# A change to a kernel

A Trainium2 kernel in raw Bass. Each change is traced through the code before it is run; then its result is given, and at the end why.

## The inputs

From the reference program:

~~~python
D_MODEL = 1024
BATCH = 1
SEQ = 256
DEPTH = 2
CONV_CH = 512
N_HEADS = 8
HEAD_DIM = 64
ATTN_CH = N_HEADS * HEAD_DIM
D_MIX = CONV_CH + ATTN_CH
D_IN = 2 * CONV_CH + 3 * ATTN_CH
CONV_K = 31
GRID_W = 64
WIN_R = 8
WIN_C = 16
Q_CB = 16
N_CB = GRID_W // Q_CB
BAND_C = Q_CB + WIN_C
D_FF = 2816
N_EXPERTS = 8
TOP_K = 2
D_FF_EXPERT = 3584
MOE_BLK = 128
N_DENSE = (DEPTH + 1) // 2
N_MOE = DEPTH // 2
D_PLE = 256
LN_EPS = 1e-5
DEEPNORM_ALPHA = (2.0 * DEPTH) ** 0.25
DEEPNORM_BETA = (8.0 * DEPTH) ** -0.25
CTX_LEN = 256
ATT_HEADS = 8
ATT_KV_HEADS = 2
ATT_HEAD_DIM = 64
ATT_WIDTH = ATT_HEADS * ATT_HEAD_DIM
KV_WIDTH = ATT_KV_HEADS * ATT_HEAD_DIM
WINDOW = 128
BLOCK = 128
ROPE_BASE = 10000.0
M_HEADS = 4
M_HEAD_DIM = 128
M_WIDTH = M_HEADS * M_HEAD_DIM
CONV_K_2 = 5
CHUNK = 128
N_DIR = 2
MIX_WIDTH = ATT_WIDTH + M_WIDTH
EPS = 1e-6
IN_COLS = 2 * ATT_WIDTH + 2 * KV_WIDTH + 5 * M_WIDTH + 2 * N_DIR * M_HEADS
_drawn_inputs = setup_inputs
def setup_inputs(seed=0):
    out = dict(first_inputs(seed))
    for name, value in second_inputs(seed + 1).items():
        if name != "x":
            out[name + "_2"] = value
    return out
def setup_inputs(seed=0):
    import zlib
    import numpy as np
    out = dict(_drawn_inputs(seed))
    spreads = {}
    factors = {'b_in': 4.811,
     'conv_b': 4.771,
     'conv_ln_g': 8.0,
     'conv_ln_b': 8.0,
     'rpb': 8.0,
     'ple_gate_b': 8.0,
     'b_ada_2': 5.401,
     'norm_g_2': 8.0,
     'conv_b_2': 176.654,
     'sink_2': 8.0,
     'head_g_2': 8.0,
     'final_g_2': 23.657}
    for name, (base, spread) in spreads.items():
        noise = np.random.default_rng([zlib.crc32(name.encode()), seed]).standard_normal(out[name].shape)
        drawn = base * np.exp(spread * noise) if base else spread * noise
        out[name] = __import__('jax').numpy.asarray(drawn.astype(out[name].dtype))
    for name, factor in factors.items():
        out[name] = (out[name] * factor).astype(out[name].dtype)
    return out
~~~

## The kernel

This version passes the check below. Parts that the changes do not touch are left out, as marked.

~~~python
from contextlib import ExitStack
import numpy as np
import concourse.bass as bass
from concourse import mybir
F32 = mybir.dt.float32
ALU = mybir.AluOpType
ACT = mybir.ActivationFunctionType
AX = mybir.AxisListType
P = 128
T = 256
TT = T // P
D = 1024
KC = D // P
# ... lines 14 to 24 left out
EXPERTS = 8
# ... lines 26 to 36 left out
UC = 2048
GW = UC // KC
SLOTS = 6
GROUPS_DENSE = D_FF // GW
GROUPS_EXPERT = D_FFE // GW
UNITS_IN = 10
UNITS_ADA = 3 * D // GW
UNITS_OUT = D // GW
# ... lines 45 to 48 left out
CAP = 96
UNITS = MOE_START + EXPERTS * MOE_UNITS + DEPTH * (len(UNITS_IN2) + UNITS_OUT)
# ... lines 51 to 53 left out
class Columns:
    def __init__(self):
        self.at, self.n = {}, 0
    def add(self, name, n):
        self.at[name] = (self.n, n)
        self.n += n
    def __call__(self, name, j=0, n=1):
        a = self.at[name][0] + j
        return slice(a, a + n)
    def all(self, name):
        a, n = self.at[name]
        return slice(a, a + n)
def param_columns():
# ... lines 67 to 72 left out
                        ("b_ada", 3 * KC), ("norm_g", KC), ("conv_w2", 2 * M_HEADS * CONV_K2),
                        ("conv_b2", 2 * M_HEADS), ("gate_b", 4 * M_HEADS), ("sink", HEADS), ("head_g", M_HEADS)):
            c.add(f"{name}{l}", n)
    c.add("w_router", KC * EXPERTS)
    c.add("final_g", KC)
    c.add("cond", KC * 2)
# ... lines 79 to 89 stand in the diff
    with ExitStack() as ctx:
        def sb(name, shape):
            return ctx.enter_context(nc.sbuf_tensor(name, shape, F32))
        ring = sb("ring", [P, SLOTS, UC])
        par = sb("par", [P, PC.n])
        con = sb("con", [P, CN.n])
        xc = sb("xc", [P, KC, 2 * T])
        small = sb("small", [P, 640])
        crowded = ctx.enter_context(nc.sbuf_tensor("crowded", [P, EXPERTS], mybir.dt.int32))
# ... lines 99 to 101 left out
        def carver(space, limit):
            at = [0]
            def carve(*shape):
                n = int(np.prod(shape))
                v = space[:, at[0]:at[0] + n]
                at[0] += n
                assert at[0] <= limit, at[0]
                names = "abcd"[:len(shape)]
                if len(shape) > 1:
                    v = v.rearrange(f"p ({' '.join(names)}) -> p {' '.join(names)}",
                                    **{k: s for k, s in zip(names[1:], shape[1:])})
# ... lines 113 to 119 stand in the diff
        nsink = cut(DEPTH, HEADS)
        rmax, rsum, rinv = cut(4, 2), cut(4, 2), cut(4, 2)
        esink = cut(4, 1)
        logits, gexp, gate = cut(TT, 8), cut(TT, 8), cut(TT, 8)
        gmax, gsum = cut(TT, 8), cut(TT, 1)
        rank_t = cut(TT, 8)
        gi, gf, lf, labs = cut(4, 8), cut(4, 8), cut(4, 8), cut(4, 8)
        cut = carver(work, WORK)
        cen, sq = cut(KC, T), cut(KC, T)
        res, mix1, ple = cut(KC, T), cut(KC, T), cut(KC, T)
        h_tok = cut(TT, D)
        glu, conv_acc = cut(CC, T + 2 * PAD1), cut(CC, T)
        q1, k1, v1 = cut(CC, T), cut(CC, T), cut(TT, CONV_CH)
        relb = cut(TT, HEADS, T)
        prob1, pt1 = cut(3, TT, T), cut(2, TT, T)
        p_sb = cut(DEPTH, 2, T)
# ... lines 136 to 141 stand in the diff
        sel_gt = cut(T)
        xg, y_sb = cut(KC, CAP), cut(D)
        moe_silu_sb, moe_act_sb = cut(2, 2, CAP), cut(2, 2, CAP)
        slot_of, gate_c = cut(TT, EXPERTS + 1), cut(TT, EXPERTS + 1)
        gate_diag, gate_row = cut(TT, P), cut(T)
        counts = cut(8)
        cut = carver(work, WORK)
# ... lines 149 to 169 left out
        cut = carver(work[:, pre_at:pre_at + 8 * 2 * SEG2], 8 * 2 * SEG2)
        adiag, amask, decay = cut(8, P), cut(8, P), cut(8, P)
        num, inter_s = cut(M_HEADS, M_DH + 1), cut(M_HEADS, M_DH + 1)
        names = """weights_used inputs_loaded late_loaded rel_loaded rel_ready out_stored
            norm_src norm_centered norm_squared norm_std norm_scaled norm_out norm_out_a coef_out
            cond_ready cond_row prep_done glu_gate glu_out qk_out v_out mod_out conv_mixed
# ... lines 176 to 193 left out
        ident, ones, zeros = con[:, CN.all("ident")], con[:, CN.all("ones")], con[:, CN.all("zeros")]
# ... lines 195 to 198 left out
        def before(name):
# ... lines 200 to 226 left out
        def _(eng):
# ... lines 228 to 245 left out
            def mm(o, lhs, rhs, start, stop, **kw):
                ins = eng.matmul(o, lhs, rhs, start=start, stop=stop, **kw)
                if release[0]:
                    ins.then_inc(s["weights_used"], 1)
                    release[0] = False
                return ins
            def norm(name, src, chunks, n, centred=True, bank=0):
                k, base = normk(name), before(name)
                if centred:
                    o = fill(("mean", name), bank, (s["norm_centered"], base + chunks))
                    for c in range(chunks):
                        if k > 1:
                            eng.wait_ge(*source(name, c))
                        last = mm(o[:, 0:n], ones, src[:, c, 0:n], c == 0, c == chunks - 1)
# ... lines 260 to 262 left out
                for c in range(chunks):
                    eng.wait_ge(s["norm_squared"], base + c + 1)
                    last = mm(o[:, 0:n], ones, b[:, c, 0:n], c == 0, c == chunks - 1)
# ... lines 266 to 274 left out
            def features(w, col, o, src, n, kc=KC, wide=GW):
                for c in range(kc):
                    if kc == KC:
                        chunk_ready(c)
                    last = mm(o, w[:, c * wide + col:c * wide + col + P], src[:, c, 0:n], c == 0, c == kc - 1)
                return last
            def tokens(w, cols, o, src, tile):
                for c in range(KC):
                    last = mm(o, src[:, c, tile * P:tile * P + P], w[:, c * GW:c * GW + cols],
                              c == 0, c == KC - 1)
                return last
            def block1_projection(l):
# ... lines 287 to 296 left out
                    features(w, P, o[:, T:2 * T], xc, T).then_inc(bank_full[4 + j % 4], 1)
                for j in range(2):
                    w = next_unit()
                    o = fill(("v", l, j), 4 + j, (s["v_out"], 2 * l + j + 1))
                    tokens(w, GW, o[:, 0:T], xc, 0)
                    tokens(w, GW, o[:, T:2 * T], xc, 1).then_inc(bank_full[4 + j], 1)
# ... lines 303 to 322 stand in the diff
            def block1_attention(l, filler):
                eng.wait_ge(s["qk_out"], CC * (l + 1))
                eng.wait_ge(s["v_out"], 2 * (l + 1))
                for i in range(HEADS + 3):
                    next(filler, None)
                    if i < HEADS:
                        b, p0 = 2 + i % 2, DH * (i % 2)
                        o = fill(("s", l, i), b, (s["nbr_scored"], HEADS * l + i + 1))
                        for t in range(TT):
                            last = mm(o[:, t * T:(t + 1) * T], q1[p0:p0 + DH, i // 2, t * P:t * P + P],
                                      k1[p0:p0 + DH, i // 2, :], True, True)
                        last.then_inc(bank_full[b], 1)
                    if 2 <= i < HEADS + 2:
# ... lines 336 to 339 left out
                        for t in range(TT):
                            for kt in range(TT):
                                last = eng.transpose(o[:, kt * T + t * P:kt * T + t * P + P],
                                                     prob1[:, h % 3, t, kt * P:kt * P + P], ident)
                        last.then_inc(bank_full[b], 1)
                    if i >= 3:
# ... lines 346 to 349 left out
                        for kt in range(TT):
                            last = mm(o2[DH * (h % 2):DH * (h % 2) + DH, 0:T],
# ... lines 352 to 380 left out
            def router():
                o = fill(("logits",), 0, (s["logits_out"], 1))
                for t in range(TT):
                    for c in range(KC):
                        last = mm(o[:, t * 8:t * 8 + 8], xc[:, c, t * P:t * P + P],
                                  par[:, PC("w_router", c * EXPERTS, EXPERTS)], c == 0, c == KC - 1)
                last.then_inc(bank_full[0], 1)
            def places():
                eng.wait_ge(s["chosen_out"], 1)
                o = fill(("places",), 0, (s["places_out"], 1))
                mm(o[:, 0:8], con[:, CN.all("tri_f")], rank_t[:, 0, :], True, True)
                mm(o[:, 8:16], con[:, CN.all("tri_f")], rank_t[:, 1, :], True, False)
                mm(o[:, 8:16], ones, rank_t[:, 0, :], False, True)
                mm(o[:, 16:24], ones, rank_t[:, 0, :], True, False)
                mm(o[:, 16:24], ones, rank_t[:, 1, :], False, True).then_inc(bank_full[0], 1)
            def turn_tokens():
                for t in range(TT):
                    for half in range(2):
                        b = 2 * t + half
                        o = fill(("htok", t, half), b, (s["h_turned"], b + 1))
                        for c in range(4):
                            last = eng.transpose(o[:, c * P:c * P + P], xc[:, 4 * half + c, t * P:t * P + P], ident)
                        last.then_inc(bank_full[b], 1)
            def moe():
# ... lines 405 to 410 left out
                def gather(nxt):
                    eng.wait_ge(s["moe_sel"], nxt + 1)
                    for half in range(2):
                        for c in range(4):
                            for t in range(TT):
                                f = 4 * half + c
                                last = mm(ps[:, half, c * CAP:(c + 1) * CAP], h_tok[:, t, f * P:f * P + P],
                                          sel[:, t, :], t == 0, t == TT - 1)
                        last.then_inc(s["moe_gathered"], 1)
                def turn(nxt):
                    eng.wait_ge(s["moe_sel_g"], nxt + 1)
                    for t in range(TT):
                        eng.transpose(ps[0:CAP, 7, t * P:t * P + P], sel_g[:, t, :], ident)
                    mm(ps[:, 7, T:2 * T], ones, gate_diag.rearrange("p a b -> p (a b)"), True, True)\
# ... lines 425 to 440 left out
                def few_up(w, g, c, k):
                    at = (2 * c + k) * CAP
                    return features(w, c * P, ps[:, 6 + g % 2, at:at + CAP], xg, CAP)
                def few_down(w, g):
                    for c in range(2):
                        for half in range(2):
                            last = mm(ps[0:CAP, 4 + half, :], moe_act_sb[:, g % 2, c, :],
# ... lines 448 to 452 left out
                def all_down(w, g):
                    first, final = g == 0, g == G - 1
                    for c in range(2):
                        for o in range(KC):
                            last = mm(ps[:, o // 2, (o % 2) * T:(o % 2) * T + T],
# ... lines 458 to 463 left out
                with eng.Fori(0, EXPERTS) as it:
# ... lines 465 to 474 left out
                    with eng.Else():
# ... lines 476 to 482 left out
                        for c in range(KC):
                            ins = mm(ps[:, c // 2, (c % 2) * T:(c % 2) * T + T], y_sb[0:CAP, c * P:c * P + P],
# ... lines 485 to 488 left out
                unit_no[0] = ubase + EXPERTS * MOE_UNITS
                for b in range(8):
                    readers[b] = source("ln2_1", 0)
            def ffn():
                for b in range(4):
                    o = fill(("dense", "y", b), b, (s["res_added"], b + 1))
                    mm(o, zeros, con[:, 0:512], True, False)
# ... lines 496 to 499 left out
                for g in range(GROUPS_DENSE + 1):
# ... lines 501 to 511 left out
                    if g >= 1:
# ... lines 513 to 515 left out
                        for c in range(2):
                            for o in range(KC):
                                mm(ps[:, o // 2, (o % 2) * T:(o % 2) * T + T],
                                   w[:, c * D + o * P:c * D + o * P + P], a[:, c, :], False, False,
                                   skip_group_check=True)
                for b in range(4):
                    mm(ps[:, b, :], zeros, con[:, 0:512], False, True)\
# ... lines 523 to 525 left out
            def block2_projection(l):
# ... lines 527 to 539 left out
                for u in range(2):
                    w = next_unit()
                    for t in range(4):
                        o = fill(("mv", l, u, t), t, (s["mv_copied"], 8 * l + 4 * u + t + 1))
                        tokens(w, GW, o[:, 0:GW], xn, t).then_inc(bank_full[t], 1)
# ... lines 545 to 561 left out
                for u in range(2):
                    w = next_unit()
                    for t in range(q_tiles):
                        o = fill(("mo", l, u, t), t, (s["mos_out"], 8 * l + q_tiles * u + t + 1))
                        tokens(w, GW, o[:, 0:GW], xn, t).then_inc(bank_full[t], 1)
                for c in range(CC + 1):
# ... lines 568 to 571 left out
                    mm(o[:, 0:T], con[:, CN.all("rot")], src, True, True).then_inc(bank_full[b], 1)
            def mlstm(l):
                eng.wait_ge(s["lf_out"], l + 1)
                o = fill(("cum", l), 0, (s["cum_out"], l + 1))
                mm(o[:, 0:16], con[:, CN.all("tri_f")], lf[:, :, 0:4], True, True)
                mm(o[:, 16:32], con[:, CN.all("tri_b")], lf[:, :, 4:8], True, True)
                mm(o[:, 32:64], ones, lf[:, :, :].rearrange("p a b -> p (a b)"), True, True)\
# ... lines 579 to 581 left out
                for j in range(4):
                    k = step_no(l, j)
                    eng.wait_ge(s["adiag_out"], k)
                    for half in range(2):
                        o = fill(("arow", l, j, half), 2 + half, (s["decay_masked"], k))
                        mm(o, ones, adiag[:, 4 * half:4 * half + 4, :].rearrange("p a b -> p (a b)"), True, True)\
# ... lines 588 to 591 left out
                    for d in range(2):
# ... lines 593 to 596 left out
                        if rows:
                            o = fill(("sc", l, j, d), 0, (s["qk_weighted"], g))
                            for h in range(M_HEADS):
                                last = mm(o[:, h * P:h * P + P], cqk[:, h, tok], cqk[:, M_HEADS + h, tok], True, True)
                            last.then_inc(bank_full[0], 1)
                        o = fill(("kt", l, j, d), 1, (s["keys_weighted"], g))
                        for h in range(M_HEADS):
                            last = eng.transpose(o[:, h * P:h * P + P], cqk[:, M_HEADS + h, tok], ident)
                        last.then_inc(bank_full[1], 1)
                        if rows:
                            eng.wait_ge(s["state_out"], max(g + l - 1, 9 * l + 1))
                            for half in range(2):
                                o = fill(("inter", l, j, d, half), 2 + half, (s["inter_scaled"], g))
                                for h in range(2):
                                    last = mm(o[:, h * 129:h * 129 + 129], cqk[:, 2 * half + h, tok],
# ... lines 612 to 615 left out
                        if rows:
                            eng.wait_ge(s["qk_weighted"], g)
                            o = fill(("wt", l, j, d), 0, (s["qk_turned"], g))
                            for h in range(M_HEADS):
                                last = eng.transpose(o[:, h * P:h * P + P], wqk[:, h, :], ident)
# ... lines 621 to 623 left out
                        if rows:
                            eng.wait_ge(s["qk_turned"], g)
                            for half in range(2):
                                o = fill(("intra", l, j, d, half), 2 + half, (s["mh_out"], g))
                                for h in range(2):
                                    last = mm(o[:, h * 129:h * 129 + 129], wqk_t[:, 2 * half + h, :],
# ... lines 630 to 632 left out
                        for half in range(2):
                            o = fill(("ds", l, j, d, half), half, (s["state_out"], g + l + 1))
                            for h in range(2):
                                last = mm(o[:, h * 129:h * 129 + 129], kw[:, 2 * half + h, :],
# ... lines 637 to 640 left out
            def mlstm_turn(l):
                eng.wait_ge(s["mh_normed"], l + 1)
                for t in range(4 if l == 0 else 2):
                    o = fill(("mt", l, t), t, (s["mh_mixed"], 4 * l + t + 1))
                    for h in range(M_HEADS):
                        last = eng.transpose(o[:, h * P:h * P + P], hs[:, t, h * P:h * P + P], ident)
                    last.then_inc(bank_full[t], 1)
            def block2_attention(l):
# ... lines 649 to 651 left out
                for n in range(len(items) + ATT_LAG):
                    if n < len(items):
# ... lines 654 to 659 left out
                        mm(o[:, cols], aq[p0:p0 + DH, i, qt * P:qt * P + P], ak[p0:p0 + DH, keys], True, True)\
                            .then_inc(bank_full[b], 1)
                    if 3 <= n < len(items) + 3:
# ... lines 663 to 667 left out
                        o = fill(("at",) + item, b, (s["att_turned"], k))
                        for kt in range(kts):
                            last = eng.transpose(o[:, kt * P:kt * P + P], prob2[:, k % 4, kt * P:kt * P + P], ident)
                        last.then_inc(bank_full[b], 1)
                    if 4 <= n < len(items) + 4:
# ... lines 673 to 678 left out
                        for kt in range(kts):
                            vt = kt if qt < TT else TT + kt
                            last = mm(o2[DH * half:DH * half + DH, qt * P:qt * P + P],
# ... lines 682 to 686 left out
            def out_half(l, w, c, o, half):
                n = 2 * T if l == 0 else T
                for k in range(CC * half, CC * half + CC):
                    last = mm(o[:, 0:n], w[:, k * GW + (c % 2) * P:k * GW + (c % 2) * P + P], mix2[:, k, 0:n],
# ... lines 691 to 754 left out
        def _(eng):
            eng.dma_start(con[:, 0:CN.early], consts[:, 0:CN.early]).then_inc(s["inputs_loaded"], 16)
            eng.dma_start(xc[:, :, 0:T], x_t).then_inc(s["inputs_loaded"], 16)
            eng.dma_start(par[:, :], params).then_inc(s["inputs_loaded"], 16)
# ... lines 759 to 772 left out
        def _(eng):
            eng.wait_ge(s["late_loaded"], 16 * N_LATE)
            for l in range(DEPTH):
# ... lines 776 to 782 left out
                for t in range(TT):
                    mask = con[:, CN("nbr_mask", t * T, T)].unsqueeze(1).broadcast_to([P, HEADS, T])
                    eng.tensor_tensor(relb[:, t], relb[:, t], mask, ALU.add).then_inc(s["rel_ready"], 1)
        @block.scalar
        def _(eng):
            def norm(name, chunks, n, centred=True, src=None):
                k, base = normk(name), before(name)
# ... lines 790 to 795 left out
                        to, a = sq2, src
                    eng.activation(to[:, c, 0:n], a[:, c, 0:n], ACT.Square).then_inc(s["norm_squared"], 1)
                o, eps = (std1, "eps5") if centred else (std2, "eps6")
                v = tile(eng, "var", name)
                eng.activation(o[:, 0:n], v[:, 0:n], ACT.Sqrt, bias=con[:, CN(eps)], scale=1.0 / (chunks * P))\
                    .then_inc(s["norm_std"], 1)
# ... lines 802 to 808 stand in the diff
                for c in range(KC):
                    eng.wait_ge(s["norm_scaled"], before(f"rms{l}") + c + 1)
                    v = xn[:, c, T:2 * T]
                    eng.activation(v, v, ACT.Identity, bias=mod[:, l, c, 1:2], scale=coef[:, c, 1:2])\
                        .then_inc(s["norm_out_a"], 1)
            def block1_projection(l):
                for j in range(CC):
# ... lines 816 to 818 left out
                    eng.activation(sig_sb[:, j % 2, :], o[:, T:2 * T], ACT.Sigmoid, bias=par[:, PC(f"b_g{l}", j)])\
                        .then_inc(s["glu_gate"], 1)
                for j in range(CC):
                    o = tile(eng, "qk", l, j)
                    eng.activation(q1[:, j, :], o[:, 0:T], ACT.Identity, bias=bq_s[:, l, j:j + 1], scale=DH ** -0.5)
                    eng.activation(k1[:, j, :], o[:, T:2 * T], ACT.Identity, bias=par[:, PC(f"b_k{l}", j)])\
                        .then_inc(s["qk_out"], 1)
            def conv_silu(l):
                for j in range(CC):
                    eng.wait_ge(s["norm_scaled"], before(f"conv{l}") + j + 1)
                    eng.activation(mix1[:, j, :], cen[:, j, :], ACT.Silu, bias=par[:, PC(f"conv_ln_b{l}", j)],
                                   scale=par[:, PC(f"conv_ln_g{l}", j)]).then_inc(s["conv_mixed"], 1)
            def block1_attention(l, filler):
                for i in range(HEADS + 4):
                    next(filler, None)
                    if 3 <= i < HEADS + 3:
                        o = tile(eng, "pt", l, i - 3)
                        eng.activation(pt1[:, (i - 3) % 2].rearrange("p a b -> p (a b)"), o, ACT.Copy)\
# ... lines 837 to 844 left out
                    if i >= 5 and i % 2 == 1:
                        h2 = (i - 5) // 2
                        o = tile(eng, "o", l, h2)
                        eng.activation(mix1[:, CC + h2, :], o[:, 0:T], ACT.Copy).then_inc(s["nbr_out"], 1)
            def block1_out(l):
                for c in range(KC):
                    o = tile(eng, "mix", l, c)
                    eng.activation(sq[:, c, :], o[:, 0:T], ACT.Identity, bias=par[:, PC(f"b_out{l}", c)])\
                        .then_inc(s["mix_biased"], 1)
            def ple_products(l):
                for c in range(4):
                    o = tile(eng, "ple", l, c)
                    eng.activation(ple[:, 2 * c:2 * c + 2, :].rearrange("p a b -> p (a b)"), o, ACT.Copy)\
                        .then_inc(s["ple_copied"], 1)
                for c in range(KC):
# ... lines 860 to 862 left out
                    eng.activation(sig_sb[:, c % 2, :], o[:, 0:T], ACT.Sigmoid,
                                   bias=par[:, PC(f"ple_gate_b{l}", c)]).then_inc(s["ple_gate"], 1)
# ... lines 865 to 867 left out
            def tokens_copy():
                for t in range(TT):
                    for half in range(2):
                        o = tile(eng, "htok", t, half)
                        eng.activation(h_tok[:, t, half * 512:half * 512 + 512], o, ACT.Copy).then_inc(s["h_turned"], 1)
            def moe():
                G = GROUPS_EXPERT
                def gathered(nxt):
                    eng.wait_ge(s["moe_gathered"], nxt * 2 + 1)
                    eng.activation(xg[:, 0:4, :].rearrange("p a b -> p (a b)"), ps[:, 0, 0:4 * CAP], ACT.Copy)\
                        .then_inc(s["moe_xg_a"], 1)
                def gates_turned(nxt):
                    eng.wait_ge(s["moe_turned"], nxt + 1)
                    eng.activation(sel_gt[0:CAP, :], ps[0:CAP, 7, 0:T], ACT.Copy)
                    eng.activation(gate_row, ps[:, 7, T:2 * T], ACT.Copy).then_inc(s["moe_gates_turned"], 1)
# ... lines 883 to 885 left out
                with eng.Fori(0, EXPERTS) as it:
                    is_crowded = eng.value_load(crowded[0:1, bass.ds(it, 1)], min_val=0, max_val=1)
                    with eng.If(is_crowded != 0):
                        for g in range(G):
                            b = 4 + 2 * (g % 2)
                            eng.wait_ge(s["moe_h"], it * G + (g + 1))
                            eng.activation(silu_sb[:, g % 2], ps[:, b:b + 2, 0:T], ACT.Silu).then_inc(s["moe_silu"], 1)
                        eng.sem_inc(s["moe_y_a"], 1)
                    with eng.Else():
                        for g in range(G):
                            h = ps[:, 6 + g % 2, 0:4 * CAP].rearrange("p (c k n) -> p c k n", c=2, k=2)
                            eng.wait_ge(s["moe_h"], it * G + (g + 1))
                            eng.activation(moe_silu_sb[:, g % 2], h[:, :, 0, :], ACT.Silu).then_inc(s["moe_silu"], 1)
                        eng.wait_ge(s["moe_y"], it + 1)
                        eng.activation(y_sb[0:CAP, 0:512], ps[0:CAP, 4, :], ACT.Copy).then_inc(s["moe_y_a"], 1)
                    gathered(it + 1)
                    gates_turned(it + 1)
            def ffn():
                for g in range(GROUPS_DENSE):
                    for c in range(2):
                        b = 4 + 2 * (g % 2) + c
                        eng.wait_ge(bank_full[b], before_ffn[b] + g // 2 + 1)
                        eng.activation(silu_sb[:, g % 2, c, :], ps[:, b, 0:T], ACT.Silu).then_inc(s["ffn_silu"], 1)
            def block2_projection(l):
# ... lines 910 to 913 left out
                for c in range(2 * M_HEADS):
                    o = tile(eng, "pre", l, c)
                    sg = segs if c < M_HEADS else 2
                    eng.activation(pre[:, c, 0:sg, PAD2:PAD2 + T],
                                   o[:, 0:sg * T].rearrange("p (a b) -> p a b", b=T), ACT.Copy)\
                        .then_inc(s["pre_copied"], 1)
                for u in range(2):
                    for t in range(4):
                        o = tile(eng, "mv", l, u, t)
                        eng.activation(mv[:, t, 2 * u:2 * u + 2, 0:M_DH],
                                       o[:, 0:GW].rearrange("p (a b) -> p a b", b=M_DH), ACT.Copy)\
                            .then_inc(s["mv_copied"], 1)
                for c in range(CC + 1):
                    o = tile(eng, "aqk", l, c)
                    if c < CC:
                        eng.activation(aq[:, c, 0:n_q], o[:, 0:n_q], ACT.Copy, scale=DH ** -0.5)\
                            .then_inc(s["aqk_copied"], 1)
                    else:
                        eng.activation(ak, o, ACT.Copy).then_inc(s["aqk_copied"], 1)
                for c in range(CC):
                    o = tile(eng, "az", l, c)
                    eng.activation(azs[:, c, 0:n_q], o[:, 0:n_q], ACT.Silu).then_inc(s["azs_out"], 1)
                for c in range(M_HEADS):
                    o = tile(eng, "mz", l, c)
                    eng.activation(mzs[:, c, 0:n_q], o[:, 0:n_q], ACT.Silu).then_inc(s["mzs_out"], 1)
                for c in range(2 * M_HEADS):
                    eng.wait_ge(s["conv2_acc"], 8 * l + c + 1)
                    n = n_q if c < M_HEADS else 2 * T
                    eng.activation(cqk[:, c, 0:n], cqk[:, c, 0:n], ACT.Silu, bias=par[:, PC(f"conv_b2{l}", c)])\
                        .then_inc(s["cqk_out"], 1)
                for u in range(2):
                    for t in range(q_tiles):
                        o = tile(eng, "mo", l, u, t)
                        eng.activation(mos[:, t, u * GW:(u + 1) * GW], o[:, 0:GW], ACT.Sigmoid)\
                            .then_inc(s["mos_out"], 1)
            def mlstm(l):
# ... lines 950 to 952 left out
                eng.activation(labs, labs, ACT.Ln, bias=con[:, CN("one")]).then_inc(s["lf_ln"], 1)
                for j in range(4):
# ... lines 955 to 966 left out
                    for d in range(2):
# ... lines 968 to 971 left out
                        if rows:
                            if g > 1:
                                eng.wait_ge(s["mh_out"], g - 1)
                            for half in range(2):
                                o = tile(eng, "inter", l, j, d, half)
                                for h in range(2):
                                    n = 2 * half + h
                                    ins = eng.activation(inter_s[:, n, :], o[:, h * 129:h * 129 + 129], ACT.Copy,
# ... lines 980 to 985 left out
                        if rows:
                            o = tile(eng, "wt", l, j, d)
                            eng.activation(wqk_t.rearrange("p a b -> p (a b)"), o, ACT.Copy).then_inc(s["qk_turned"], 1)
# ... lines 989 to 995 left out
            def mlstm_std(l):
# ... lines 997 to 999 left out
                eng.activation(rms_i[:, 0:n], rms_s[:, 0:n], ACT.Sqrt, bias=con[:, CN("eps6")], scale=1.0 / M_DH)\
                    .then_inc(s["mh_std"], 1)
            def block2_attention(l):
                items = att_items(l)
                for n in range(len(items) + ATT_LAG):
                    if 4 <= n < len(items) + 4:
# ... lines 1006 to 1008 left out
                        o = tile(eng, "at", *item)
                        eng.activation(pt2[:, k % 2, 0:w], o[:, 0:w], ACT.Copy).then_inc(s["att_turned"], 1)
                    if n < len(items):
# ... lines 1012 to 1016 left out
                        eng.activation(esink[:, k % 4, :], par[:, PC(f"sink{l}", h)], ACT.Exp,
                                       bias=rmax[:, k % 4, 0:1])
                        eng.activation(prob2[:, k % 4, 0:w], prob2[:, k % 4, 0:w], ACT.Exp,
                                       bias=rmax[:, k % 4, 0:1], accum_out=rsum[:, k % 4, 0:1])\
                            .then_inc(s["att_exp"], 1)
                    yield
            eng.wait_ge(s["inputs_loaded"], 16 * N_INPUTS)
# ... lines 1024 to 1032 stand in the diff
                for _ in range(3):
                    next(filler)
                norm(f"conv{l}", CC, T)
                conv_silu(l)
                block1_attention(l, filler)
                for _ in filler:
# ... lines 1039 to 1058 left out
        def _(eng):
# ... lines 1060 to 1066 left out
            def norm(name, src, chunks, n, gain, centred=True, dst=None):
                k, base = normk(name), before(name)
# ... lines 1069 to 1087 left out
            def layer_gain(g, b, dst):
                def f(c, a):
                    return eng.tensor_scalar(dst[:, c, 0:T], a[:, c, 0:T], par[:, PC(g, c)], par[:, PC(b, c)],
                                             ALU.mult, ALU.add)
                return f
            def block1_projection(l):
                for j in range(CC):
                    o = tile(eng, "glu", l, j)
                    eng.wait_ge(s["glu_gate"], CC * l + j + 1)
                    eng.scalar_tensor_tensor(out=glu[:, j, PAD1:PAD1 + T], in0=o[:, 0:T],
                                             scalar=par[:, PC(f"b_a{l}", j)], in1=sig_sb[:, j % 2, :],
                                             op0=ALU.add, op1=ALU.mult).then_inc(s["glu_out"], 1)
            def conv(l):
                eng.wait_ge(s["glu_out"], CC * (l + 1))
                first = order[0]
                for tap in range(CONV_K):
                    for j in range(CC):
                        w = par[:, PC(f"conv_w{l}", j * CONV_K + tap)]
# ... lines 1106 to 1108 left out
                        if tap == 0:
                            ins = eng.tensor_scalar(conv_acc[:, j, :], src, w, par[:, PC(f"conv_b{l}", j)],
# ... lines 1111 to 1121 left out
            def values(l):
                for j in range(2):
                    o = tile(eng, "v", l, j)
                    bias = rows(par[:, PC(f"b_v{l}", j * GW, GW)], TT)
                    eng.tensor_tensor(v1[:, :, j * GW:(j + 1) * GW], o.rearrange("p (a b) -> p a b", b=GW), bias,
                                      ALU.add).then_inc(s["v_out"], 1)
            def conditions(l):
                o = tile(eng, "mod", l)
                m = mod[:, l]
                bias = par[:, PC.all(f"b_ada{l}")].unsqueeze(2).broadcast_to([P, 3 * KC, 2])
# ... lines 1132 to 1160 left out
            def routing():
# ... lines 1162 to 1168 left out
                before = con[:, CN.all("before")].rearrange("p (a b) -> p a b", b=8)
                for t in range(TT):
# ... lines 1171 to 1176 left out
                    link(eng.tensor_tensor(ge, ge, before, ALU.mult))
# ... lines 1178 to 1199 left out
            def moe():
# ... lines 1201 to 1205 left out
                def select(e):
                    place = slot_of[:, :, bass.ds(e, 1)].broadcast_to([P, TT, CAP])
                    gates = gate_c[:, :, bass.ds(e, 1)]
                    eng.tensor_tensor(sel, rows(con[:, CN.all("slot")], TT), place, ALU.is_equal)\
                        .then_inc(s["moe_sel"], 1)
                    eng.tensor_tensor(gate_diag, rows(ident, TT), gates.broadcast_to([P, TT, P]), ALU.mult)
# ... lines 1212 to 1219 left out
                with eng.Fori(0, EXPERTS) as it:
# ... lines 1221 to 1256 left out
                eng.wait_ge(s["moe_added"], 4 * EXPERTS + 4)
# ... lines 1258 to 1285 left out
            def coefficients(l):
                g = par[:, PC.all(f"norm_g{l}")].unsqueeze(2).broadcast_to([P, KC, 2])
# ... lines 1288 to 1296 left out
            def gates2(l):
                for t in range(4):
                    o = tile(eng, "vg", l, t)
                    eng.tensor_copy(vtok[:, t, :], o[:, 0:P])
                    gb = PC(f"gate_b{l}", 0, 8), PC(f"gate_b{l}", 8, 8)
                    eng.tensor_tensor(gi[:, t, :], o[:, P:P + 8], par[:, gb[0]], ALU.add)
                    eng.tensor_tensor(gf[:, t, :], o[:, P + 8:P + 16], par[:, gb[1]], ALU.add).then_inc(s["vg_out"], 1)
# ... lines 1304 to 1306 left out
            def conv2(l):
                for c2 in range(0, 2 * M_HEADS, 2):
                    sg = 1 if l == 1 and c2 < M_HEADS else 2
                    eng.wait_ge(s["pre_copied"], 8 * l + c2 + 2)
                    for tap in range(CONV_K2):
                        for c in (c2, c2 + 1):
                            w = par[:, PC(f"conv_w2{l}", c * CONV_K2 + tap)]
# ... lines 1314 to 1328 left out
            def rope(l):
                for c in range(CC + 1):
                    o = tile(eng, "rope", l, c)
                    v = aq[:, c, 0:T] if c < CC else ak[:, 0:T]
                    link(eng.tensor_tensor(rope_t, o[:, 0:T], con[:, CN.all("sin")], ALU.mult))
                    link(eng.tensor_tensor(v, v, con[:, CN.all("cos")], ALU.mult))
                    eng.tensor_tensor(v, v, rope_t, ALU.add).then_inc(s["rope_out"], 1)
                    eng.wait_ge(s["rope_out"], 5 * l + c + 1)
            def mlstm(l):
# ... lines 1338 to 1351 left out
                def diagonals(j):
                    for d in range(2):
                        n = slice(4 * d, 4 * d + 4)
                        ins = eng.tensor_tensor(adiag[:, n, :], rows(ident, 4),
# ... lines 1356 to 1359 left out
                for j in range(4):
# ... lines 1361 to 1368 left out
                    for d in range(2):
                        n = slice(4 * d, 4 * d + 4)
                        ins = eng.tensor_tensor(amask[:, n, :], arow[:, n, :],
                                                rows(con[:, CN.all("mask_b" if d else "mask_f")], 4), ALU.add)
# ... lines 1373 to 1450 left out
            def mlstm_post(l):
# ... lines 1452 to 1466 left out
                for t in range(tiles):
                    o = tile(eng, "mt", l, t)
                    for h in range(M_HEADS):
                        ins = eng.scalar_tensor_tensor(out=mix2[:, CC + h, t * P:t * P + P], in0=o[:, h * P:h * P + P],
                                                       scalar=par[:, PC(f"head_g{l}", h)],
                                                       in1=mzs[:, h, t * P:t * P + P], op0=ALU.mult, op1=ALU.mult)
                    ins.then_inc(s["mh_mixed"], 1)
            def block2_attention(l):
# ... lines 1475 to 1478 left out
                for n in range(len(items) + ATT_LAG):
# ... lines 1480 to 1488 left out
                    if n < len(items):
# ... lines 1490 to 1494 left out
                        if n >= 4:
                            tile(eng, "at", *items[n - 4])
                        pr = prob2[:, k % 4, 0:w]
                        if qt < TT:
                            eng.tensor_tensor(pr, o, con[:, CN("win_mask", qt * 2 * T, 2 * T)], ALU.add)\
# ... lines 1500 to 1517 left out
                        ins = eng.scalar_tensor_tensor(out=v, in0=o[:, e * T:(e + 1) * T],
                                                       scalar=mod[:, l, 2 * KC + c, e:e + 1], in1=v,
                                                       op0=ALU.mult, op1=ALU.add)
                    ins.then_inc(s["x_added"], 1)
                eng.wait_ge(s["x_added"], KC * (l + 1))
            eng.wait_ge(s["inputs_loaded"], 16 * N_INPUTS)
# ... lines 1524 to 1529 stand in the diff
            norm("in", xc, KC, T, layer_gain("ln_in_g", "ln_in_b", xc))
            for l in range(DEPTH):
                block1_projection(l)
                conv(l)
                values(l)
# ... lines 1535 to 1560 left out
            norm("final", xc, KC, T,
                 lambda c, a: eng.tensor_scalar(cen[:, c, :], cen[:, c, :], par[:, PC("final_g", c)], None, ALU.mult),
                 centred=False, dst=cen)
def weight_units(a):
    units = np.zeros((UNITS, P, UC), np.float32)
# ... lines 1566 to 1572 left out
    def whole(w):
        for c in range(0, w.shape[1], GW):
            columns(w, [(c, c + GW)])
    def ffn(w1, w3, w2):
        groups = w1.shape[1] // GW
        for g in range(groups + 1):
            if g < groups:
                columns(w1, [(g * GW, (g + 1) * GW)])
                columns(w3, [(g * GW, (g + 1) * GW)])
            if g:
                put(w2[(g - 1) * GW:g * GW], None)
    for l in range(DEPTH):
# ... lines 1585 to 1590 left out
        for j in range(2):
            columns(w, [(q0 + 1024 + j * GW, q0 + 1024 + (j + 1) * GW)])
# ... lines 1593 to 1598 left out
        else:
            for e in range(EXPERTS):
                ffn(a["moe_w1"][0, e], a["moe_w3"][0, e], a["moe_w2"][0, e])
    A = 512
    at = dict(aq=0, ak=A, av=A + 128, az=A + 256, mq=2 * A + 256, mk=3 * A + 256, mv=4 * A + 256, mo=5 * A + 256,
# ... lines 1604 to 1606 left out
    for l in range(DEPTH):
        w = a["w_in_2"][l]
        seen = {}
        for name in UNITS_IN2:
            u = seen.get(name, 0)
            seen[name] = u + 1
            if name == "vg":
                columns(w, [(at["av"], at["av"] + P), (at["mi"], at["mi"] + 16)])
            elif name == "ak":
                columns(w, [(at["ak"], at["ak"] + P)])
            elif name in ("aq", "az"):
                columns(w, pairs(at[name], 2 * u) + pairs(at[name], 2 * u + 1))
            else:
                columns(w, [(at[name] + u * GW, at[name] + (u + 1) * GW)])
# ... lines 1621 to 1625 left out
def param_tile(a):
    t = np.zeros((P, PC.n), np.float32)
    def col(name, v):
        t[:, PC.all(name)] = v.reshape(-1, P).T
    def row(name, v):
        t[:, PC.all(name)] = v.reshape(1, -1)
    col("ln_in_g", a["ln_in_g"]), col("ln_in_b", a["ln_in_b"])
    for l in range(DEPTH):
# ... lines 1634 to 1637 left out
        t[:, PC.all(f"conv_w{l}")] = a["conv_w"][l].reshape(CONV_K, CC, P).transpose(2, 1, 0).reshape(P, -1)
        t[:, PC.all(f"conv_w2{l}")] = a["conv_w_2"][l].reshape(CONV_K2, 8, P).transpose(2, 1, 0).reshape(P, -1)
# ... lines 1640 to 1644 left out
    t[:, PC.all("w_router")] = a["w_router"][0].reshape(KC, P, EXPERTS).transpose(1, 0, 2).reshape(P, -1)
    col("final_g", a["final_g_2"])
    t[:, PC.all("cond")] = np.stack([a["c_2"].reshape(-1), a["c_ctx_2"].reshape(-1)]).reshape(2, KC, P)\
        .transpose(2, 1, 0).reshape(P, -1)
    return t
def const_tile():
    t = np.zeros((P, CN.n), np.float32)
    i = np.arange(P)
    t[:, CN.all("ident")] = np.eye(P)
    t[:, CN.all("ones")] = 1
    t[:, CN.all("tri_f")] = i[:, None] <= i[None, :]
    t[:, CN.all("tri_b")] = i[:, None] >= i[None, :]
    t[:, CN.all("mask_f")] = np.where(i[None, :] <= i[:, None], 0, NEG)
    t[:, CN.all("mask_b")] = np.where(i[None, :] >= i[:, None], 0, NEG)
    rot = np.zeros((P, P), np.float32)
# ... lines 1660 to 1664 left out
    t[:, CN.all("rot")] = rot
# ... lines 1666 to 1668 left out
    for m in i:
        ang = (row if m % DH < 32 else col) * inv[m % 16]
        t[m, CN.all("cos")], t[m, CN.all("sin")] = np.cos(ang), np.sin(ang)
    win = np.zeros((P, TT, 2 * T), np.float32)
    nbr = np.zeros((P, TT, T), np.float32)
    kc = np.arange(T) % GRID_W
    for qt in range(TT):
        q = qt * P + i
        win[:, qt, 0:T] = np.where(np.abs(q[:, None] - tok[None, :]) <= WINDOW, 0, NEG)
        w0 = np.clip(q % GRID_W - WIN_C // 2, 0, GRID_W - WIN_C)
# ... lines 1679 to 1684 stand in the diff
    t[:, CN.all("eps5")], t[:, CN.all("eps6")], t[:, CN.all("one")] = 1e-5, 1e-6, 1
    return t
def relative_rows(rpb):
    out = np.zeros((DEPTH, GRID_W, HEADS, 2 * ROWS - 1, GRID_W), np.float32)
    for c in range(GRID_W):
        lo, hi = max(0, c - 15), min(GRID_W, c + 16)
# ... lines 1691 to 1714 left out
~~~

## The check

Each version is built for the chip and then run in the instruction-level simulator with its race detector on. The run must end, and the outputs must be finite and agree with the reference within bounds. A version can fail by a data race, a semaphore race, a deadlock, NaN or inf, wrong values, a read of memory that it has not written, or a refusal by the build. The simulator fills memory that was never written with NaN and refuses most reads of bytes that still belong to an earlier tile.

## Change 1, to the kernel above

~~~diff
--- before.py
+++ after.py
@@ -79,11 +79,11 @@
     return c
 def const_columns():
     c = Columns()
-    for name, n in (("ones", P), ("ident", P), ("zeros", P), ("tri_f", P), ("eps5", 1), ("eps6", 1), ("one", 1),
+    for name, n in (("ones", P), ("ident", P), ("zeros", P), ("tri_f", P), ("eps5", 1), ("eps6", 1), ("one", 1), ("fold", 2),
                     ("tri_b", P), ("mask_f", P), ("mask_b", P), ("rot", P), ("cos", T), ("sin", T), ("win_mask", TT * 2 * T), ("slot", CAP),
                     ("nbr_mask", TT * T), ("before", EXPERTS * EXPERTS)):
         c.add(name, n)
-    c.early = c.at["eps5"][0] + 3
+    c.early = c.at["eps5"][0] + 5
     return c
 PC, CN = param_columns(), const_columns()
 def build(nc, weights, params, consts, x_t, ctx_t, p_t, rel, out):
@@ -113,7 +113,6 @@
                 return v
             return carve
         cut = carver(small, 640)
-        cond_s = cut(KC * 2)
         mod = cut(DEPTH, 3 * KC, 2)
         coef = cut(KC, 2)
         bq_s = cut(DEPTH, CC)
@@ -136,6 +135,7 @@
         act_sb, silu_sb = cut(2, 2, T), cut(2, 2, T)
         cond_row = cut(2, T)
         std1, rstd1, sig_sb = cut(T), cut(T), cut(2, T)
+        cond_s = cut(KC, 32)
         gcmp, geq = (act_sb[:, i, 0, 0:TT * 64].rearrange("p (a b) -> p a b", b=64) for i in range(2))
         cut = carver(relb.rearrange("p a b c -> p (a b c)"), TT * HEADS * T)
         sel, sel_g = cut(TT, CAP), cut(TT, CAP)
@@ -303,20 +303,21 @@
             def conditions(l):
                 eng.wait_ge(s["cond_ready"], 1)
                 mod_t = fill(("mod", l), 0, (s["mod_out"], l + 1))
-                cond = cond_s.rearrange("p (c e) -> p c e", e=2)
                 for u in range(UNITS_ADA + 1):
                     if u < UNITS_ADA:
                         w = next_unit()
                         o = fill(("row", l, u), 1, (s["cond_row"], UNITS_ADA * l + u + 1))
                         for c in range(KC):
-                            last = mm(o[0:2, 0:GW], cond[:, c, :], w[:, c * GW:(c + 1) * GW], c == 0, c == KC - 1)
+                            at = 32 * (c % 4)
+                            last = mm(o[at:at + 32, 0:GW], cond_s[:, c, :], w[:, c * GW:(c + 1) * GW],
+                                      c < 4, c >= KC - 4)
                         last.then_inc(bank_full[1], 1)
                     if u >= 1:
                         eng.wait_ge(s["cond_row"], UNITS_ADA * l + u)
                         for half in range(2):
                             at = 2 * (2 * (u - 1) + half)
-                            last = eng.transpose(mod_t[:, at:at + 2], cond_row[0:2, (u - 1) % 2, half * P:half * P + P],
-                                                 ident[0:2, 0:2])
+                            last = mm(mod_t[:, at:at + 2], cond_row[:, (u - 1) % 2, half * P:half * P + P],
+                                      con[:, CN.all("fold")], True, True)
                     if u == UNITS_ADA:
                         last.then_inc(bank_full[0], 1)
                     yield
@@ -802,7 +803,7 @@
             def conditions(l):
                 for u in range(UNITS_ADA):
                     o = tile(eng, "row", l, u)
-                    eng.activation(cond_row[0:2, u % 2, :], o[0:2, 0:GW], ACT.Copy).then_inc(s["cond_row"], 1)
+                    eng.activation(cond_row[:, u % 2, :], o[:, 0:GW], ACT.Copy).then_inc(s["cond_row"], 1)
                     yield
             def modulate(l):
                 eng.wait_ge(s["coef_out"], l + 1)
@@ -1024,9 +1025,10 @@
             eng.dma_start(con[:, CN.early:], consts[:, CN.early:]).then_inc(s["late_loaded"], 16)
             eng.dma_start(p_sb, p_t).then_inc(s["late_loaded"], 16)
             eng.dma_start(xc[:, :, T:2 * T], ctx_t).then_inc(s["late_loaded"], 16)
-            eng.activation(cond_s, par[:, PC.all("cond")], ACT.Silu).then_inc(s["cond_ready"], 1)
+            eng.wait_ge(s["prep_done"], 1)
+            eng.activation(cond_s[:, :, 0:2], par[:, PC.all("cond")].rearrange("p (c e) -> p c e", e=2), ACT.Silu)\
+                .then_inc(s["cond_ready"], 1)
             norm("in", KC, T)
-            eng.wait_ge(s["prep_done"], 1)
             for l in range(DEPTH):
                 block1_projection(l)
                 filler = conditions(l)
@@ -1524,6 +1526,7 @@
             for l in range(DEPTH):
                 eng.tensor_scalar(bq_s[:, l, :], par[:, PC.all(f"b_q{l}")], DH ** -0.5, None, ALU.mult)
                 eng.tensor_scalar(nsink[:, l, :], par[:, PC.all(f"sink{l}")], -1.0, None, ALU.mult)
+            eng.memset(cond_s, 0.0)
             eng.memset(glu[:, :, 0:PAD1], 0.0)
             eng.memset(glu[:, :, PAD1 + T:], 0.0).then_inc(s["prep_done"], 1)
             eng.wait_ge(s["prep_done"], 1)
@@ -1679,6 +1682,8 @@
         nbr[:, qt] = np.where((kc[None, :] >= w0[:, None]) & (kc[None, :] < w0[:, None] + WIN_C), 0, NEG)
     t[:, CN.all("win_mask")] = win.reshape(P, -1)
     t[:, CN.all("nbr_mask")] = nbr.reshape(P, -1)
+    for e in range(2):
+        t[e::32, CN("fold", e)] = 1
     t[:, CN.all("slot")] = np.arange(CAP)[None, :]
     e = np.arange(EXPERTS)
     t[:, CN.all("before")] = (e[None, :] < e[:, None]).reshape(1, -1)
~~~

### Trace

1. The diff in its order.
 - `const_columns`: adds `("fold", 2)` after `one`; `c.early` becomes `eps5 + 5`.
 - `small`: loses `cond_s` (16 words).
 - `work`, first layout: gains `cond_s = cut(KC, 32)` after `sig_sb`.
 - TensorE `conditions`: row products go to four 32-partition strips of bank 1; the two transposes become one product with `fold` into bank 0.
 - ScalarE `conditions`: copies all 128 partitions of the row.
 - ScalarE start: `prep_done` wait moves up before the Silu; the Silu writes `cond_s[:, :, 0:2]`.
 - VectorE start: `memset(cond_s, 0.0)`.
 - `const_tile`: fills `fold`.

2. Constants. The order is eps5, eps6, one, fold(2), so from eps5 the early part needs 1+1+1+2 = 5 columns, which is what `c.early` says. `dma_start(con[:, 0:CN.early], ...)` carries fold among the first inputs, which ScalarE and VectorE await through `inputs_loaded`. TensorE reaches fold only after `wait_ge(s["cond_ready"], 1)`, which follows the Silu and so that wait. `con[:, 0:512]`, used as the moving operand elsewhere, still spans ones, ident, zeros and tri_f. The later names are reached by name, so the shift by two columns moves them all together. The second DMA starts at `CN.early`, so no gap arises.

3. Values of fold. `t[e::32, CN("fold", e)] = 1` sets rows 0, 32, 64, 96 in column 0 and rows 1, 33, 65, 97 in column 1. The rest stay 0.

4. Space. `small` shrinks. The first `work` layout grows by 256 words, 1 KiB per partition: up to `sig_sb` the cuts reach about 28792 words (PAD1 taken as 15), now 29048. `WORK` and the second layout are in left-out lines, so the total against the limit cannot be formed. Nothing printed contradicts a fit.

5. Does another tile share the bytes of `cond_s` while it lives? In the first layout the only overlays printed are `gcmp`/`geq` on `act_sb`, and the `sel` family on `relb`. Neither touches a cut made after `sig_sb`. The second layout starts over with `carver(work, WORK)`, so it may cover `cond_s`. The question is whether it is written between `conditions(0)` and `conditions(1)`. `weight_units` emits for each l the block 1 units with ffn or MoE, and only afterwards a second `for l in range(DEPTH)` over `w_in_2`. `UNITS` likewise places all block 2 units after the experts. Hence both condition passes finish inside the first layout's time: each is exhausted by `for _ in filler` in its block 1. Block 2 writers come after the MoE layer and its chain of waits on TensorE, so the last read of `cond_s` is long past.

6. First writes. VectorE runs `memset(cond_s, 0.0)`, then two glu memsets, the last carrying `prep_done`. ScalarE now waits `prep_done >= 1`, then writes the Silu over columns 0:2, then increments `cond_ready`. Could ScalarE's write pass the memset? VectorE is a strict FIFO by the Trainium skill's PSUM and TensorE pages, and the increment sits on the second glu memset, a later op of the same engine. TensorE is ordered behind both writers: the memset through `prep_done`, the Silu through `cond_ready`. All 32 columns of each chunk are therefore defined.

7. Shapes: output `[128, 8, 2]`; `par` cond has 16 columns viewed as `(c e)` with e=2, matching `param_tile`'s transpose order. Can the earlier wait deadlock? VectorE's prep steps before `prep_done` are tensor_scalar and memset ops on loaded parameters; none printed waits for ScalarE. The DMA starts above the wait were already issued. The later wait's protection of `bq_s` is kept, because the same engine passed the same wait earlier.

8. Row products, trip u=0. For c=0..3, `at` = 0, 32, 64, 96 with start True; for c=4..7, `at` = 0, 32, 64, 96 with stop True. Strip j holds chunk j plus chunk j+4, columns 0:256. Four groups are open at once in bank 1. Does one start wipe another's bits? The Trainium skill's PSUM page gives the zero region as bank × written quadrants; M is 32, so each start clears its own quadrant only, and chunk j+4 adds. The output starts 0/32/64/96 are the column tiles that its TensorE page names, and K is the full 128 rows, so no different row tiles meet in the bank.

9. Completion. The increment sits on c=7, strip 96. Could strip 0 still be unfinished? The TensorE page states that matmuls complete in program order even across tiles, so one increment on the last suffices. ScalarE waits through `tile(eng, "row", l, u)` before reading, and `fill` makes TensorE wait for `cond_row` before row u+1 overwrites the bank. No two engines are in bank 1 together.

10. ScalarE copy: `cond_row[:, u % 2, :]` is `[128, 256]`, and the source is `o[:, 0:GW]`, GW = 256. All four quadrants were written, so rows 2..31 of each are exact zeros rather than unwritten. PSUM read, fp32 SBUF write: legal.

11. Slot reuse: copy u writes slot u%2; the readers of that slot are the fold products for row u-2, issued by TensorE in iteration u-1. Row u's products come after them in iteration u, and copy u waits for row u's bank. For u=2: slot 0 was read in iteration 1, before row 2. Ordered. Last: iteration 12 makes no row and reads slot 1 (row 11) after `cond_row >= 12l + 12`.

12. Fold product: stationary `[128, 128]`, moving `[128, 2]`, output `mod_t[:, at:at+2]`. Entry (m, e) is the sum over rows e, 32+e, 64+e, 96+e: the four partial sums, the full contraction over 8 chunks. `at` runs 0 to 46, and 48 columns match 3·KC·2. Each is start and stop, so overwriting; earlier columns keep their data when bits are cleared.

13. Does swapping `eng.transpose` for `mm` disturb `release`? `next_unit` is followed at once by a row `mm`, which consumes the flag. By the fold products it is False, in the last trip too, so `weights_used` counts are unchanged.

14. Weighing. The riskiest new access is the four interleaved accumulations in bank 1; quadrant-wise zero regions with the pairing c, c+4 close it. The move of `cond_s` into `work` closes on block 2 coming after both layers. What stays unseen is the value of `WORK` and how the simulator's group check views four open strips. No printed line leads to a failure, so the forecast is a pass.

Verdict before the run: it passes the check (chance of passing: 82 in 100).

### Result

The version passed the check. It also gave the right result on a Trainium2 chip.

## Why change 1 passed

A near version failed with a data race:

~~~text
RaceCondition: Single-core race (core 0)
READ(con) without proper synchronization with prior op WRITE(con) that updates late_loaded to 16, but this READ only waited on late_loaded >= 0. The prior op is SDMA packets on HWDGE queue of Activation (qActDynamicHW) engines 0,1,2,3,4,5,6,7,8,9,10,11,12,13,14,15 (#0 on engine 0).
Prior Instruction I-5945 : ACT DMACopy wait:S[inputs_loaded]>=48 out=[dt.float32@con_set+515:[[3237, 128], [1, 2722]]] in=[dt.float32@consts_set+515:[[3237, 128], [1, 2722]]] queue=qActDynamicHW mode=Copy oob_is_err=True cce_op=AluOpType.bypass single_packet=False ant_dge_precooked=True  update:S[late_loaded]+=16
[cut]
~~~

From that version to this one:

~~~diff
--- before.py
+++ after.py
@@ -80,9 +80,9 @@
 def const_columns():
     c = Columns()
-    for name, n in (("ones", P), ("ident", P), ("zeros", P), ("tri_f", P), ("eps5", 1), ("eps6", 1), ("one", 1),
+    for name, n in (("ones", P), ("ident", P), ("zeros", P), ("tri_f", P), ("eps5", 1), ("eps6", 1), ("one", 1), ("fold", 2),
                     ("tri_b", P), ("mask_f", P), ("mask_b", P), ("rot", P), ("cos", T), ("sin", T), ("win_mask", TT * 2 * T), ("slot", CAP),
-                    ("nbr_mask", TT * T), ("before", EXPERTS * EXPERTS), ("fold", 2)):
+                    ("nbr_mask", TT * T), ("before", EXPERTS * EXPERTS)):
         c.add(name, n)
-    c.early = c.at["eps5"][0] + 3
+    c.early = c.at["eps5"][0] + 5
     return c
 PC, CN = param_columns(), const_columns()
~~~

The easiest place to break was the source of `fold`. TensorE now reads `con[:, CN.all("fold")]` in `conditions`, where the removed `eng.transpose` read `ident`, an early constant.

TensorE waits there for `cond_ready`. ScalarE raises it by the Silu, after `inputs_loaded` reached 48, as the message's wait shows. So only columns below `CN.early` are ordered. Four blocks of 128 precede `eps5`, which sits at 512. With `fold` after `one` and `c.early = c.at["eps5"][0] + 5`, the early DMA covers columns 0 to 516, and `fold` is 515 and 516.

In the near version `fold` was last and `c.early` was 515. The message names that late DMA: `con_set+515`, 2722 columns, to 3237, updating `late_loaded`, while the read waited on `late_loaded >= 0`. The reading instruction is cut; the `fold` product is the likely one, being the reader whose columns the hunk moves. The rule is the message's, and the DMA skill page agrees: only the full completion count says that the data has landed.

The other new risk, four open sums in bank 1, is closed by the PSUM page: `start` clears bits per quadrant, and `at = 32 * (c % 4)` gives each sum its own.

The trace in hindsight. Step 2 decided it: it counted the five early columns and tied `fold` to `cond_ready` behind `inputs_loaded`. The near version's race shows that this was the right place to look. Step 1 is false where it says "the two transposes become one product": the loop over `half` still runs twice, so each trip with u >= 1 makes two products, 24 per layer. Steps 4 and 5 rested partly on left-out lines: the value of `WORK`, and the second layout's first writers. The pass shows that the build accepted the space and the simulator the four open strips, and the chip's right result supports the quadrant-wise clearing argued in step 8.

To carry over. When a constant gains an early reader on another engine, compute its column against the split between the two loads, and check that the reader's waits lead back to the DMA that carries that column.
